# A change to a kernel

A Trainium2 kernel in raw Bass. Each change is traced through the code before it is run; then its result is given, and at the end why.

## The inputs

From the reference program:

~~~python
D_MODEL = 1024
BATCH = 1
SEQ = 512
DEPTH = 2
CHUNK = 64
D_RWKV = D_MODEL // 2
HEAD_SIZE = 64
N_HEADS = D_RWKV // HEAD_SIZE
D_DECAY_LORA = max(32, int(round(1.8 * D_MODEL ** 0.5 / 32)) * 32)
D_AAA_LORA = max(32, int(round(1.8 * D_MODEL ** 0.5 / 32)) * 32)
D_MV_LORA = max(32, int(round(0.7 * D_MODEL ** 0.5 / 32)) * 32)
D_GATE_LORA = max(32, int(round(0.6 * D_MODEL ** 0.8 / 32)) * 32)
D_POOL = D_MODEL // 2
POOL_WINDOWS = (2, 4, 8, 16)
N_POOL_GROUPS = len(POOL_WINDOWS)
POOL_GROUP = D_POOL // N_POOL_GROUPS
D_FF = ((8 * D_MODEL // 3 + 255) // 256) * 256
N_SHIFT = 3 * D_RWKV + D_DECAY_LORA + D_AAA_LORA + D_GATE_LORA
N_IN = N_SHIFT + D_POOL + 2 * D_MODEL
N_MOD = 6 * D_MODEL
EPS_RMS = 1e-6
EPS_GN = 64e-5
GRID_W = 64
PLE_DIM = 256
EPS = 1e-6
GLA_HEADS = 4
GLA_DK = 128
GLA_DV = 256
GLA_KEY = GLA_HEADS * GLA_DK
GLA_VAL = GLA_HEADS * GLA_DV
GLA_RANK = 16
GLA_TAU = 16.0
GLA_CHUNK = 64
ATTN_HEADS = 8
ATTN_KV_HEADS = 2
HEAD_DIM = 128
def setup_inputs(seed=0):
    out = dict(first_inputs(seed))
    for name, value in second_inputs(seed + 1).items():
        if name != "x":
            out[name + "_2"] = value
    return out
def setup_inputs(seed=0):
    import zlib
    import numpy as np
    out = dict(_drawn_inputs(seed))
    spreads = {}
    factors = {'mu_v': 2.956,
     'w_up': 4.793,
     'a0': 4.62,
     'v0': 5.582,
     'lnx_b': 8.0,
     'g_q_norm_2': 8.0,
     'g_k_norm_2': 8.0}
    for name, (base, spread) in spreads.items():
        noise = np.random.default_rng([zlib.crc32(name.encode()), seed]).standard_normal(out[name].shape)
        drawn = base * np.exp(spread * noise) if base else spread * noise
        out[name] = __import__('jax').numpy.asarray(drawn.astype(out[name].dtype))
    for name, factor in factors.items():
        out[name] = (out[name] * factor).astype(out[name].dtype)
    return out
~~~

## The kernel

This version passes the check below. Parts that the changes do not touch are left out, as marked.

~~~python
from contextlib import ExitStack
import numpy as np
import concourse.bass as bass
from concourse import mybir
F32 = mybir.dt.float32
F32R = mybir.dt.float32r
ALU = mybir.AluOpType
ACT = mybir.ActivationFunctionType
AX = mybir.AxisListType
P = 128
T = 512
NCH = T // P
D = 1024
DT = D // P
# ... lines 15 to 52 left out
K_ID, K_ONES, K_HEADS, K_ROT, K_STRICT, K_INCL, K_INCLREV, K_LEVEL = 0, 1, 2, 3, 4, 5, 6, 7
NK = K_LEVEL + len(LEVELS)
# ... lines 55 to 59 left out
        self.sems, self.count, self.at = {}, {}, {}
    def sem(self, name):
        if name not in self.sems:
            self.sems[name] = self.ctx.enter_context(self.nc.semaphore(name))
            self.count[name] = 0
        return self.sems[name]
    def passed(self, name, key=None, by=1):
        self.sem(name)
        self.count[name] += by
        if key is not None:
            self.at[(name, key)] = self.count[name]
        return self.count[name]
    def value(self, name, key):
        return self.known[(name, key)] if self.known else 1
def emit(nc, known, wstream, ada_slabs, xT, c_rows, cols, consts, rope, inv_count, small, out):
    with ExitStack() as ctx:
# ... lines 76 to 78 left out
        def fixed(name, shape, dt=F32):
            o = place[0]
            place[0] += (int(np.prod(shape[1:])) * 4 + 31) // 32 * 32
            return nc.alloc_sbuf_tensor_at(name, shape, dt, offset=o)
        x = fixed("x", [P, DT, T])
        in_hi = fixed("in_hi", [P, DT, T], F32R)
        in_lo = fixed("in_lo", [P, DT, T], F32R)
        raw = [fixed(f"raw{i}", [P, SLAB, P]) for i in range(2)]
        w_hi = [fixed(f"w_hi{i}", [P, SLAB, P], F32R) for i in range(2)]
        w_lo = [fixed(f"w_lo{i}", [P, SLAB, P], F32R) for i in range(2)]
        col = fixed("col", [P, NCOL])
        kst = fixed("kst", [P, NK, P])
        inv_cnt = fixed("inv_cnt", [P, 4, 16])
        sml = fixed("sml", [P, 4, 512])
        mod = fixed("mod", [P, 48])
        gsc = fixed("gsc", [P, 16])
        omk = fixed("omk", [P, 8])
# ... lines 96 to 101 stand in the diff
            o = arena + int(kb * 1024)
            assert o + int(np.prod(shape[1:])) * 4 <= nc.sbuf_usable_end, name
            return nc.alloc_sbuf_tensor_at(name, shape, dt, offset=o)
# ... lines 105 to 137 left out
        yb_lo = ar("yb_lo", 24, [P, 4, T], F32R)
        mx_lo = ar("mx_lo", 0, [P, DT, T], F32R)
# ... lines 140 to 146 stand in the diff
        gin = [[ar(f"gin{i}{j}", 40 + 4 * i + 2 * j, [P, T]) for j in range(2)] for i in range(2)]
        mt_ = [ar(f"mt_{i}", 48 + 2 * i, [P, T]) for i in range(2)]
# ... lines 149 to 196 left out
        yy = ar("yy", 4, [P, DT, T])
# ... lines 198 to 208 left out
        BANKS = {"lin": (0, 3), "bg": (3, 1), "aux": (4, 4)}
# ... lines 210 to 219 left out
        sem, count, passed = sig.sem, sig.value, sig.passed
        def done(job):
            pool, n, _, _ = jobs[job]
            return sem(f"{pool}_done"), n + 1
        def bank_of(job):
            return psum[jobs[job][2]]
        def bank_read(job):
            return sem(f"bank{jobs[job][2]}_read")
        def turn(job):
            return jobs[job][3] + 1
        def moved(job):
            return bank_read(job), turn(job)
# ... lines 232 to 235 left out
        def _(pe):
            seen = set()
            def begin(name, pool):
                n = used[pool]
                first, banks = BANKS[pool]
# ... lines 241 to 248 left out
            def done_sem(name):
                return sem(f"{jobs[name][0]}_done")
# ... lines 251 to 270 left out
            def linear(name, blocks, hi, lo, ready):
# ... lines 272 to 284 left out
                ins.then_inc(done_sem(name), 1)
# ... lines 286 to 288 left out
            def group(members, ready):
                banks = [begin(name, "lin") for name, _, _, _ in members]
                for k in range(DT):
                    pe.wait_ge(sem(ready(k)[0]), count(*ready(k)))
                    seen.add(ready(k))
                    for (name, matrix, l, m), bank in zip(members, banks):
# ... lines 295 to 298 left out
                        if k == DT - 1:
                            ins.then_inc(done_sem(name), 1)
# ... lines 301 to 307 left out
            def fill(n):
                for at in range(side["at"], min(side["at"] + n, DT * len(side["jobs"]))):
# ... lines 310 to 318 left out
                    if k == DT - 1:
                        ins.then_inc(done_sem(name), 1)
# ... lines 321 to 325 left out
            def ones_sum(name, src, which, ready=None):
                bank = begin(name, "aux")
                if ready:
                    pe.wait_ge(sem(ready[0]), count(*ready))
                pe.matmul(bank[:], kst[:, which, :], src, start=True, stop=True).then_inc(done_sem(name), 1)
                close(name)
            def token_sums(bank, src, first, last):
                for t in range(NCH):
                    ins = pe.matmul(bank[:, t:t + 1], src[:, t * P:(t + 1) * P], kst[:, K_ONES, 0:1],
                                    start=(first and t == 0), stop=last, skip_group_check=True)
                return ins
            def norm_sum(key, parts=False):
                name = ("norm", key)
                bank = begin(name, "aux")
                if parts:
                    for i in range(DT):
                        pe.wait_ge(sem("sq_ready"), count("sq_ready", (key, i)))
                        ins = token_sums(bank, sq_[i % 2], i == 0, i == DT - 1)
                        if i < DT - 1:
# ... lines 345 to 359 stand in the diff
                for i, src in enumerate((b_f, k_f, v_f)):
                    name = ("tok", l, c, i)
                    bank = begin(name, "aux")
                    pe.wait_ge(sem("wkv_in"), count("wkv_in", l))
                    for d in range(RT):
                        ins = pe.transpose(bank[:, d * P:(d + 1) * P], src[:, d, cs], kst[:, K_ID, :])
                    ins.then_inc(done_sem(name), 1)
                    close(name)
                for h in range(NH):
# ... lines 369 to 374 left out
                    pe.matmul(bank[:, 256:512].rearrange("p (a t) -> p a t", a=2),
                                        k_f[rows, d, cs], rhs, start=True, stop=True).then_inc(done_sem(name), 1)
                    close(name)
                for g in range(2):
# ... lines 379 to 385 left out
                    ins.then_inc(done_sem(name), 1)
                    close(name)
                for v in range(1, len(LEVELS)):
                    last = v == len(LEVELS) - 1
                    for g in range(2):
# ... lines 391 to 394 left out
                        pe.wait_ge(*moved(("mam", l, c, g, v - 1) if v > 1 else ("inv_t", l, c, g)))
# ... lines 396 to 398 left out
                        ins.then_inc(done_sem(name), 1)
                        close(name)
                    for g in range(2):
                        pe.wait_ge(*moved(("am", l, c, g, v)))
                        if v > 1:
                            pe.wait_ge(*moved(("mamt", l, c, g, v - 1)))
                        if not last:
# ... lines 406 to 410 left out
                            ins.then_inc(done_sem(name), 1)
# ... lines 412 to 417 left out
                        ins.then_inc(done_sem(name), 1)
# ... lines 419 to 422 left out
                pe.wait_ge(*moved(("tok", l, c, 2)))
# ... lines 424 to 431 left out
                ins.then_inc(done_sem(name), 1)
# ... lines 433 to 436 left out
                pe.wait_ge(*moved(("w0", l, c)))
                for g in range(2):
                    pe.wait_ge(*moved(("mamt", l, c, g, len(LEVELS) - 1)))
# ... lines 440 to 442 left out
                ins.then_inc(done_sem(name), 1)
                close(name)
                fill(2)
                pe.wait_ge(*moved(("u", l, c)))
# ... lines 447 to 645 left out
            def block2(l):
# ... lines 647 to 677 left out
                for h in range(QH):
# ... lines 679 to 705 left out
                    pe.wait_ge(*moved(("av", l, NCH - 1)))
# ... lines 707 to 709 left out
                    ins.then_inc(done_sem(name), 1)
# ... lines 711 to 746 left out
        def _(act):
# ... lines 748 to 753 left out
            act.dma_start(kst[:], consts).then_inc(sem("const_in"), 16)
# ... lines 755 to 766 left out
            def root(job, dst, scale, e):
                act.wait_ge(*done(job))
                af(dst, bank_of(job)[:], ACT.Sqrt, bias=eps[:, e:e + 1], scale=scale).then_inc(bank_read(job), 1)
                act.wait_ge(bank_read(job), turn(job))
            def norm_root(key):
                job = ("norm", key)
                act.wait_ge(*done(job))
                ins = af(root4[:], bank_of(job)[:, 0:NCH], ACT.Sqrt, bias=eps[:, 0:1], scale=1.0 / D)
                ins.then_inc(bank_read(job), 1)
                act.wait_ge(bank_read(job), turn(job))
            def high_parts(key, shift_of=None):
                for i in range(DT):
                    if i < DT - 1:
                        act.wait_ge(sem("nt_ready"), count("nt_ready", (key, i)))
                    else:
                        act.wait_ge(*moved(("rs", key)))
                    if shift_of:
                        ins = af(in_hi[:, i, :], nts[i % 2][:], ACT.Identity, bias=shift_of(i))
                    else:
                        ins = af(in_hi[:, i, :], nts[i % 2][:], ACT.Copy)
                    ins.then_inc(sem("hi_ready"), 1)
                    act.wait_ge(sem("hi_ready"), passed("hi_ready", (key, i)))
            def squares(key, last=None):
                for i in range(DT):
                    if key == ("n1", 0):
                        act.wait_ge(sem("x_in"), 16)
                    elif last and i == DT - 1:
                        act.wait_ge(*moved(last))
                    else:
                        act.wait_ge(sem("x_tile"), count("x_tile", (key, i)))
                    if i >= 2:
# ... lines 798 to 803 stand in the diff
                while stored[0] < len(side_order) and closed[side_order[stored[0]]] < closed[job]:
                    gate = side_order[stored[0]]
# ... lines 806 to 808 left out
                    ins = af(stage[:], bank_of(gate)[:], ACT.Copy if gate[0] == "p" else ACT.Sigmoid)
# ... lines 810 to 818 left out
            def evac_shift(l, m, n):
# ... lines 820 to 823 left out
                af(zbuf[n % 2][:, ZPAD:ZPAD + T], bank_of(job)[:], ACT.Copy).then_inc(bank_read(job), 1)
                act.wait_ge(bank_read(job), turn(job))
            def block1(l):
# ... lines 827 to 877 left out
                for c in range(NCH):
                    for i in range(3):
# ... lines 880 to 885 left out
                        af(tok[i][:], bank[:], ACT.Copy).then_inc(bank_read(job), 1)
                        act.wait_ge(bank_read(job), turn(job))
                    for g in range(2):
# ... lines 889 to 891 left out
                        af(mi[g][:], bank_of(job)[:], ACT.Copy).then_inc(bank_read(job), 1)
                        act.wait_ge(bank_read(job), turn(job))
                    for v in range(1, len(LEVELS)):
                        for g in range(2):
# ... lines 896 to 898 left out
                            af(gm[g][:], bank_of(job)[:], ACT.Copy).then_inc(bank_read(job), 1)
# ... lines 900 to 904 left out
                    af(u0[:], bank[:], ACT.Copy).then_inc(bank_read(job), 1)
# ... lines 906 to 909 left out
                    af(u1[:], bank_of(job)[:], ACT.Copy, scale=-1.0).then_inc(bank_read(job), 1)
# ... lines 911 to 927 left out
                for d in range(4):
# ... lines 929 to 932 left out
                    ins = af(mt_[d % 2][:], bank_of(job)[:], ACT.Copy, scale=col1(l, "pool_scale", d))
# ... lines 934 to 938 left out
                for m in range(DT):
                    if m >= 2:
# ... lines 941 to 950 stand in the diff
                    af(c_act[:], c_act[:], ACT.Silu).then_inc(sem("c_ready"), 1)
                    act.wait_ge(sem("c_ready"), passed("c_ready", 1))
                ffn(l, "f", "hid")
            def ffn(l, tag, hid):
                for f in range(2):
                    for m in range(HALF):
# ... lines 957 to 959 left out
                            act.wait_ge(sem("split_ready"), count("split_ready", (hid, l, (mm - 2) // HALF, (mm - 2) % HALF)))
# ... lines 961 to 966 stand in the diff
            squares(("m1", 0), ("rs", ("nf", 0)))
            def gla_in(l, h):
                if h >= 2:
                    act.wait_ge(sem("qd_ready"), count("qd_ready", (l, h - 2)))
                for job, dst in ((("gq", l, h), gq[h % 2]), (("gk", l, h), gk[h % 2])):
                    gates_before(job, gate_st2)
                    act.wait_ge(*done(job))
                    af(dst[:], bank_of(job)[:], ACT.Copy).then_inc(bank_read(job), 1)
                    act.wait_ge(bank_read(job), turn(job))
                for t in range(NCH):
# ... lines 977 to 979 left out
                    af(gv[h % 2][:, t, :], bank_of(job)[:, 0:GDV], ACT.Copy).then_inc(bank_read(job), 1)
# ... lines 981 to 989 left out
            def gla_decay(l, h):
# ... lines 991 to 1000 left out
                for i in range(2):
                    af(ln[i][:], ln[i][:], ACT.Ln, bias=eps[:, 2:3]).then_inc(sem("log_ready"), 1)
                    act.wait_ge(sem("log_ready"), passed("log_ready", (l, h, i)))
            def gla_core(l, h):
# ... lines 1005 to 1015 left out
                for i in range(2):
# ... lines 1017 to 1019 left out
                    af(kt_[i][:].rearrange("p c t -> p (c t)"), bank_of(job)[:], ACT.Copy).then_inc(bank_read(job), 1)
                    act.wait_ge(bank_read(job), turn(job))
                for j in range(2):
                    gates_before(("go", l, h, j), gate_st2)
                    act.wait_ge(*done(("go", l, h, j)))
                    ins = af(osq[:, j, :], bank_of(("go", l, h, j))[:], ACT.Square)
# ... lines 1026 to 1033 left out
            def rope_in(key, n, before):
# ... lines 1035 to 1038 left out
                af(qraw[:], bank_of(key)[:], ACT.Copy).then_inc(bank_read(key), 1)
                act.wait_ge(bank_read(key), turn(key))
                af(asq[:], qraw[:], ACT.Square).then_inc(sem("asq_ready"), 1)
# ... lines 1042 to 1047 stand in the diff
                job = ("ra", l)
                act.wait_ge(*done(job))
                af(ra[:], bank_of(job)[:], ACT.Copy).then_inc(bank_read(job), 1)
# ... lines 1051 to 1063 left out
                for m in range(DT):
                    if m >= 2:
                        act.wait_ge(*moved(("p2a", l, m - 2)))
                    gate_back(mgs[m % 2][:], ("g2a", l, m))
                act.wait_ge(*moved(("p2a", l, DT - 1)))
                rope_in(("k", l, 0), 0, None)
                rope_in(("k", l, 1), 1, ("k", l, 0))
                for t in range(NCH):
# ... lines 1072 to 1074 left out
                    af(av[:, t, :], bank_of(job)[:, 0:256], ACT.Copy).then_inc(bank_read(job), 1)
                    act.wait_ge(bank_read(job), turn(job))
                rope_in(("q", l, 0), 2, ("k", l, 1))
                for h in range(QH):
# ... lines 1079 to 1088 left out
                    for t in range(NCH):
# ... lines 1090 to 1093 left out
                        if h:
                            act.wait_ge(*moved(("pv", l, h - 1)))
                        af(prt[:, :, t * P:(t + 1) * P], bank[:].rearrange("p (k q) -> p k q", k=NCH),
                                ACT.Copy).then_inc(bank_read(job), 1)
# ... lines 1098 to 1100 left out
                act.wait_ge(sem("split_ready"), count("split_ready", ("ao", l, DT - 1)))
                for m in range(DT):
# ... lines 1103 to 1108 stand in the diff
                high_parts(("m3", l))
                for mm in range(HT):
                    job = ("eg", l, mm)
                    if mm >= 2:
                        act.wait_ge(sem("split_ready"), count("split_ready", ("h2", l, (mm - 2) // HALF, (mm - 2) % HALF)))
# ... lines 1114 to 1119 stand in the diff
                    af(ee[:, m, :], bank_of(job)[:], ACT.Copy).then_inc(bank_read(job), 1)
                    act.wait_ge(bank_read(job), turn(job))
                if l == 0:
                    load_small(1, 1)
                norm_root(("m4", l))
                for i in range(DT):
                    act.wait_ge(sem("x_tile"), count("x_tile", (("pl", l), i)))
                    af(in_hi[:, i, :], x[:, i, :], ACT.Copy).then_inc(sem("hi_ready"), 1)
                    act.wait_ge(sem("hi_ready"), passed("hi_ready", (("pl", l), i)))
                for m in range(DT):
                    job = ("pg", l, m)
                    if m >= 2:
                        act.wait_ge(sem("pg_used"), count("pg_used", (l, m - 2)))
# ... lines 1133 to 1138 stand in the diff
            for l in range(DEPTH):
                block2(l)
        @block.vector
        def _(dve):
            tt, ts, stt = dve.tensor_tensor, dve.tensor_scalar, dve.scalar_tensor_tensor
            for i, e in enumerate((EPS_RMS, EPS_GN, 1.0, 0.0)):
                ins = dve.memset(eps[:, i:i + 1], e)
# ... lines 1146 to 1149 left out
                    ins.then_inc(sem("vector_step"), 1)
                    dve.wait_ge(sem("vector_step"), passed("vector_step"))
# ... lines 1152 to 1158 left out
            def split(src, hi, lo, key):
                dve.tensor_copy(hi, src).then_inc(sem("vector_step"), 1)
# ... lines 1161 to 1191 stand in the diff
                job = ("rs", key)
                rs = spread_root(key)
                for i in range(DT + 1):
# ... lines 1195 to 1202 left out
                    if i:
# ... lines 1204 to 1206 left out
                        if shift_of:
                            ins = stt(in_lo[:, j, :], nts[j % 2][:], shift_of(j), hi, ALU.add, ALU.subtract)
# ... lines 1209 to 1213 left out
            def ada(pairs):
                for n in range(ada_done[0], ada_done[0] + pairs):
# ... lines 1216 to 1225 left out
                    tt(mod[:, m:m + 2], mod[:, m:m + 2], col1(l, "ada_b", m, 2), ALU.add).then_inc(sem("vector_step"), 1)
                    dve.wait_ge(sem("vector_step"), passed("vector_step"))
                ada_done[0] += pairs
            def block1(l):
# ... lines 1230 to 1234 left out
                ins.then_inc(sem("vector_step"), 1)
                dve.wait_ge(sem("vector_step"), passed("vector_step"))
                ts(omk[:, 0:4], col1(l, "k_a", 0, 4), -1.0, 1.0, ALU.mult, ALU.add).then_inc(sem("vector_step"), 1)
                dve.wait_ge(sem("vector_step"), passed("vector_step"))
                ts(omk[:, 4:8], col1(l, "lnx_g", 0, 4), -1.0, None, ALU.mult).then_inc(sem("vector_step"), 1)
                dve.wait_ge(sem("vector_step"), passed("vector_step"))
# ... lines 1241 to 1246 left out
                        ins.then_inc(sem("vector_step"), 1)
                        dve.wait_ge(sem("vector_step"), passed("vector_step"))
                normed_inputs(("n1", l), lambda i: gsc[:, i:i + 1], lambda i: mod[:, i:i + 1])
                def shift(m, n, dst):
                    dve.wait_ge(*moved(("p", l, m)))
                    z = zbuf[n % 2]
                    tt(dst, z[:, ZPAD - 1:ZPAD - 1 + T], z[:, ZPAD:ZPAD + T], ALU.subtract).then_inc(sem("vector_step"), 1)
                    dve.wait_ge(sem("vector_step"), passed("vector_step"))
                    stt(dst, dst, col1(l, "mu", m), z[:, ZPAD:ZPAD + T], ALU.mult, ALU.add).then_inc(sem("ps_ready"), 1)
# ... lines 1256 to 1259 left out
                for d in range(RT):
                    shift(M_K + d, 3 + d, k_f[:, d, :])
                    dve.wait_ge(*moved(("za", l, d)))
                    ins = ts(qr[:, d, 0, :], k_f[:, d, :], col1(l, "k_k", d), None, ALU.mult)
                    ins.then_inc(sem("vector_step"), 1)
                    dve.wait_ge(sem("vector_step"), passed("vector_step"))
# ... lines 1266 to 1268 left out
                    ins.then_inc(sem("vector_step"), 1)
                    dve.wait_ge(sem("vector_step"), passed("vector_step"))
                    tt(k_f[:, d, :], k_f[:, d, :], nv[:], ALU.mult).then_inc(sem("vector_step"), 1)
                    dve.wait_ge(sem("vector_step"), passed("vector_step"))
                    for c in range(NCH):
                        cs = slice(c * P, (c + 1) * P)
                        dve.tensor_tensor_scan(lcum[:, d, cs], kst[:, K_ONES, :], sgw[:, d, cs], 0.0,
                                                  ALU.mult, ALU.add).then_inc(sem("vector_step"), 1)
                        dve.wait_ge(sem("vector_step"), passed("vector_step"))
                    lcd = lcum[:, d, :].rearrange("p (c t) -> p c t", c=NCH)
                    dve.tensor_copy(lmid[:, d, :], lcd[:, :, 63]).then_inc(sem("vector_step"), 1)
                    dve.wait_ge(sem("vector_step"), passed("vector_step"))
                    ins = tt(lcd, lcd, lmid[:, d, :].unsqueeze(2).to_broadcast([P, NCH, P]), ALU.subtract)
                    ins.then_inc(sem("vector_step"), 1)
                    dve.wait_ge(sem("vector_step"), passed("vector_step"))
                    ins = tt(sgw[:, d, :], lcum[:, d, :], sgw[:, d, :], ALU.subtract)
                    ins.then_inc(sem("vector_step"), 1)
                    dve.wait_ge(sem("vector_step"), passed("vector_step"))
# ... lines 1287 to 1290 left out
                ins.then_inc(sem("vector_step"), 1)
                dve.wait_ge(sem("vector_step"), passed("vector_step"))
                dve.memset(sscal[:, :, NCH - 1:NCH], 0.0).then_inc(sem("lcum_ready"), 1)
                dve.wait_ge(sem("lcum_ready"), passed("lcum_ready", l))
                for d in range(RT):
                    inv = tmp[:, d, :]
                    dve.wait_ge(*moved(("kk", l, d)))
                    ts(inv, inv, 1e-12, None, ALU.max).then_inc(sem("vector_step"), 1)
                    dve.wait_ge(sem("vector_step"), passed("vector_step"))
                    dve.reciprocal(inv, inv).then_inc(sem("vector_step"), 1)
                    dve.wait_ge(sem("vector_step"), passed("vector_step"))
                    tt(qr[:, d, 0, :], qr[:, d, 0, :], inv, ALU.mult).then_inc(sem("vector_step"), 1)
                    dve.wait_ge(sem("vector_step"), passed("vector_step"))
                    tt(b_f[:, d, :], b_f[:, d, :], qr[:, d, 0, :], ALU.mult).then_inc(sem("vector_step"), 1)
                    dve.wait_ge(sem("vector_step"), passed("vector_step"))
                    dve.wait_ge(sem("decay_ready"), count("decay_ready", (l, d)))
                    tt(qr[:, d, 0, :], qr[:, d, 0, :], sgw[:, d, :], ALU.mult).then_inc(sem("vector_step"), 1)
                    dve.wait_ge(sem("vector_step"), passed("vector_step"))
# ... lines 1309 to 1316 left out
                for d in range(RT):
                    tt(b_f[:, d, :], b_f[:, d, :], lcum[:, d, :], ALU.mult).then_inc(sem("vector_step"), 1)
                    dve.wait_ge(sem("vector_step"), passed("vector_step"))
                    tt(k_f[:, d, :], k_f[:, d, :], lcum[:, d, :], ALU.mult).then_inc(sem("vector_step"), 1)
                    dve.wait_ge(sem("vector_step"), passed("vector_step"))
                    if l:
                        shift(M_V + d, 11 + d, nv[:])
                        tt(v_f[:, d, :], v_f[:, d, :], nv[:], ALU.subtract).then_inc(sem("vector_step"), 1)
                        dve.wait_ge(sem("vector_step"), passed("vector_step"))
                        tt(v_f[:, d, :], v_f[:, d, :], gate_v[:, d, :], ALU.mult).then_inc(sem("vector_step"), 1)
                        dve.wait_ge(sem("vector_step"), passed("vector_step"))
                        tt(v_f[:, d, :], v_f[:, d, :], nv[:], ALU.add).then_inc(sem("vector_step"), 1)
                        dve.wait_ge(sem("vector_step"), passed("vector_step"))
# ... lines 1330 to 1342 left out
                for d in range(RT):
# ... lines 1344 to 1351 left out
                    tt(y, y, yr[d % 2][:], ALU.mult).then_inc(sem("vector_step"), 1)
                    dve.wait_ge(sem("vector_step"), passed("vector_step"))
                    ins = ts(y, y, omk[:, 4 + d:5 + d], col1(l, "lnx_b", d), ALU.mult, ALU.add)
                    ins.then_inc(sem("vector_step"), 1)
                    dve.wait_ge(sem("vector_step"), passed("vector_step"))
                    tt(y, y, bonus[:, d, :], ALU.add).then_inc(sem("vector_step"), 1)
                    dve.wait_ge(sem("vector_step"), passed("vector_step"))
# ... lines 1359 to 1363 left out
                for d in range(4):
                    dve.wait_ge(*moved(("pool", l, d)))
                    split(mt_[d % 2][:], yb_hi[:, d, :], yb_lo[:, d, :], ("yb", l, d))
                for m in range(DT):
# ... lines 1368 to 1373 left out
                    tt(mt_[0][:], mt_[0][:], mt_[1][:], ALU.add).then_inc(sem("vector_step"), 1)
                    dve.wait_ge(sem("vector_step"), passed("vector_step"))
                    split(mt_[0][:], mx_hi[:, m, :], mx_lo[:, m, :], ("mx", l, m))
                for m in range(DT):
                    job = ("wo", l, m)
                    dve.wait_ge(*done(job))
# ... lines 1380 to 1386 stand in the diff
                normed_inputs(("n2", l), lambda i: gsc[:, 8 + i:9 + i], lambda i: mod[:, 24 + i:25 + i])
                dve.tensor_copy(gate2[:], mod[:, 40:48]).then_inc(sem("vector_step"), 1)
                dve.wait_ge(sem("vector_step"), passed("vector_step"))
                if l == 0:
                    dve.wait_ge(sem("c_ready"), count("c_ready", 1))
                for f in range(2):
                    for m in range(HALF):
                        mm = f * HALF + m
                        dve.wait_ge(*moved(("fg", l, mm)))
# ... lines 1396 to 1403 left out
                    for m in range(DT):
                        job = ("fd", l, f, m)
                        dve.wait_ge(*done(job))
                        ins = stt(x[:, m, :], bank_of(job)[:], gate2[:, m:m + 1], x[:, m, :], ALU.mult, ALU.add)
# ... lines 1408 to 1415 stand in the diff
                    job = ("score", l, c, h)
                    dve.wait_ge(*done(job))
# ... lines 1418 to 1425 left out
                            ins.then_inc(sem("vector_step"), 1)
                            dve.wait_ge(sem("vector_step"), passed("vector_step"))
                for g in range(2):
                    ins = tt(mt[g][:], units[:, 4 * g:4 * g + 4, 0, :], four(K_LEVEL), ALU.mult)
                    ins.then_inc(sem("vector_step"), 1)
                    dve.wait_ge(sem("vector_step"), passed("vector_step"))
                    tt(mt[g][:], four(K_ID), mt[g][:], ALU.subtract).then_inc(sem("mt_ready"), 1)
                    dve.wait_ge(sem("mt_ready"), passed("mt_ready", (l, c, g)))
                for v in range(1, len(LEVELS)):
                    for g in range(2):
                        ins = tt(bm[g][:], units[:, 4 * g:4 * g + 4, 0, :], four(K_LEVEL + v), ALU.mult)
                        ins.then_inc(sem("bm_ready"), 1)
                        dve.wait_ge(sem("bm_ready"), passed("bm_ready", (l, c, g, v)))
                    for g in range(2):
                        flat = lambda t: t[:].rearrange("p j t -> p (j t)")
                        if v < len(LEVELS) - 1:
# ... lines 1442 to 1444 left out
                            dve.wait_ge(*moved(("inv_t", l, c, g)))
# ... lines 1446 to 1469 left out
                            ins.then_inc(sem("vector_step"), 1)
                            dve.wait_ge(sem("vector_step"), passed("vector_step"))
# ... lines 1472 to 1474 left out
            def four(k):
                return kst[:, k, :].unsqueeze(1).to_broadcast([P, 4, P])
# ... lines 1477 to 1491 left out
            def gla_decay(l, h):
                for i in range(2):
# ... lines 1494 to 1497 left out
                    ts(la[i][:].rearrange("p c t -> p (c t)"), bank[:], col2(l, "b_alpha", 4 * i + h), 0.0,
                            ALU.add, ALU.min).then_inc(bank_read(job), 1)
# ... lines 1500 to 1502 left out
                    tt(la[i][:], la[i][:], ln[i][:], ALU.subtract).then_inc(sem("vector_step"), 1)
                    dve.wait_ge(sem("vector_step"), passed("vector_step"))
                    for c in range(NCH):
                        dve.tensor_tensor_scan(ln[i][:, c, :], kst[:, K_ONES, :], la[i][:, c, :], 0.0,
                                                  ALU.mult, ALU.add).then_inc(sem("vector_step"), 1)
                        dve.wait_ge(sem("vector_step"), passed("vector_step"))
# ... lines 1509 to 1511 left out
                        dve.tensor_copy(dsc[1][:, 0:NCH], last).then_inc(sem("vector_step"), 1)
# ... lines 1513 to 1535 left out
            def gla_core(l, h):
# ... lines 1537 to 1565 left out
                for n in range(NCH - 1):
# ... lines 1567 to 1569 left out
                    for i in range(2):
                        part = bank[:, i * GDV:(i + 1) * GDV]
                        c = n if i == 0 else NCH - 2 - n
                        src = part
                        if n:
# ... lines 1575 to 1581 left out
                            src = gs[i][:, n, :]
# ... lines 1583 to 1607 left out
            def rope_out(key, dst):
# ... lines 1609 to 1614 left out
                tt(dst, dst, qt_[:], ALU.add).then_inc(sem("rope_ready"), 1)
# ... lines 1616 to 1641 left out
            def block2(l):
# ... lines 1643 to 1660 left out
                for h in range(QH):
# ... lines 1662 to 1669 left out
                    for t in range(NCH):
                        dve.wait_ge(*moved(("as", l, h, t)))
                        dve.reciprocal(stat[:, 2, t:t + 1], stat[:, 1, t:t + 1]).then_inc(sem("vector_step"), 1)
# ... lines 1673 to 1684 left out
                for m in range(DT):
# ... lines 1686 to 1689 left out
                    dve.wait_ge(bank_read(job), turn(job))
                    tt(mgt[:], mgt[:], ma[:, m, :], ALU.add).then_inc(sem("vector_step"), 1)
# ... lines 1692 to 1702 stand in the diff
                    split(sml[:, 1 + i, :], pp_hi[:, i, :], pp_lo[:, i, :], ("pp", l, i))
                for f in range(2):
                    for m in range(HALF):
                        mm = f * HALF + m
                        dve.wait_ge(*moved(("eg", l, mm)))
# ... lines 1708 to 1713 left out
                    for m in range(DT):
                        job = ("ed", l, f, m)
                        dve.wait_ge(*done(job))
                        bank = bank_of(job)
# ... lines 1718 to 1724 stand in the diff
                post_norm(l, "m4", "g_ffn_post", ("pl", l))
                for m in range(DT):
# ... lines 1727 to 1733 stand in the diff
        @block.gpsimd
        def _(pool):
            tt, ts = pool.tensor_tensor, pool.tensor_scalar
            def pool_window(l, d, win):
# ... lines 1738 to 1743 left out
                src, span, n = zp[:, d, :], 1, 0
                while span < win:
                    dst = zs[n % 2]
                    ins = tt(dst[:, 16:528], src[:, 16:528], src[:, 16 - span:528 - span], ALU.add)
                    ins.then_inc(sem("pool_step"), 1)
                    pool.wait_ge(sem("pool_step"), passed("pool_step"))
                    src, span, n = dst, 2 * span, n + 1
                tt(src[:, 16:32], src[:, 16:32], inv_cnt[:, d, :], ALU.mult).then_inc(sem("pool_step"), 1)
                pool.wait_ge(sem("pool_step"), passed("pool_step"))
                ts(src[:, 32:528], src[:, 32:528], 1.0 / win, 1.0, ALU.mult, ALU.mult).then_inc(sem("pool_step"), 1)
                pool.wait_ge(sem("pool_step"), passed("pool_step"))
                ins = tt(zp[:, d, 16:528], src[:, 16:528], zp[:, d, 16:528], ALU.subtract)
# ... lines 1756 to 1771 left out
        def _(sp):
            def load_ada(n):
# ... lines 1774 to 1777 left out
                if l == 1 and n < 26:
                    sp.wait_ge(*done(("wo", 0, DT - 1)))
# ... lines 1780 to 1889 left out
~~~

## The check

Each version is built for the chip and then run in the instruction-level simulator with its race detector on. The run must end, and the outputs must be finite and agree with the reference within bounds. A version can fail by a data race, a semaphore race, a deadlock, NaN or inf, wrong values, a read of memory that it has not written, or a refusal by the build. The simulator fills memory that was never written with NaN and refuses most reads of bytes that still belong to an earlier tile. The race detector takes semaphore waits and drains, with what follows from them, as order. Queue order serves between TensorE's matmuls and transposes, except in the row-tile case below; on another engine it does not order a compute instruction's write after an earlier compute instruction's read, whatever the distance. It also counts as data races, when nothing orders them, two engines on one PSUM bank and 32-partition quadrant, reads included; two matmuls from different row tiles of one tiling mode into one bank and quadrant; and two Pool instructions in which different Q7 cores both read or both write the same 16 partitions, the cores being counted from each operand's start partition. A wait on an engine's compute instruction covers its earlier compute instructions. Most reads of SBUF or PSUM bytes last written under another tensor's name are refused, padding included.

## Change 1, to the kernel above

~~~diff
--- before.py
+++ after.py
@@ -96,6 +96,7 @@
         gate2 = fixed("gate2", [P, 8])
         root4 = fixed("root4", [P, NCH])
         eps = fixed("eps", [P, 4])
+        warm = fixed("warm", [P, 1])
         order1 = [M_WA, M_GL, M_GLV] + [m + d for m in (M_K, M_R, M_V) for d in range(RT)]
         arena = place[0]
         def ar(name, kb, shape, dt=F32):
@@ -140,7 +141,7 @@
         mx_hi = ar("mx_hi", 68, [P, DT, T], F32R)
         ssq = ar("ssq", 86.25, [P, T])
         sqt = ar("sqt", 88.25, [P, T])
-        diag = ar("diag", 90.25, [P, NCH, P])
+        sqd = [sqt, ar("sqd", 90.25, [P, T])]
         nt = ar("nt", 92.25, [P, T])
         sq_ = [ssq, sqt]
         nts = [nt, sqt]
@@ -345,15 +346,20 @@
                             ins.then_inc(sem("sq_used"), 1)
                             passed("sq_used", (key, i))
                 else:
-                    pe.wait_ge(sem("ssq_ready"), count("ssq_ready", key))
-                    ins = token_sums(bank, ssq, True, True)
+                    pe.wait_ge(sem("sq_added"), count("sq_added", (key, DT - 3)))
+                    token_sums(bank, ssq, True, False)
+                    for i in (DT - 2, DT - 1):
+                        pe.wait_ge(sem("sq_ready"), count("sq_ready", (key, i)))
+                        ins = token_sums(bank, sqd[i % 2], False, i == DT - 1)
                 ins.then_inc(done_sem(name), 1)
                 close(name)
                 name = ("rs", key)
                 bank = begin(name, "aux")
-                pe.wait_ge(sem("diag_ready"), count("diag_ready", key))
-                pe.matmul(bank[:], kst[:, K_ONES, :], diag[:].rearrange("p c t -> p (c t)"),
-                          start=True, stop=True).then_inc(done_sem(name), 1)
+                pe.wait_ge(sem("root_ready"), count("root_ready", key))
+                for c in range(NCH):
+                    ins = pe.transpose(bank[:, c * P:(c + 1) * P], root4[:, c:c + 1].to_broadcast([P, P]),
+                                       kst[:, K_ID, :])
+                ins.then_inc(done_sem(name), 1)
                 close(name)
             def wkv_chunk(l, c):
                 cs = slice(c * P, (c + 1) * P)
@@ -798,6 +804,19 @@
                         act.wait_ge(sem("sq_used"), count("sq_used", (key, i - 2)))
                     af(sq_[i % 2][:], x[:, i, :], ACT.Square).then_inc(sem("sq_ready"), 1)
                     act.wait_ge(sem("sq_ready"), passed("sq_ready", (key, i)))
+            def square_tiles(key, tile, ready):
+                af(warm[:], eps[:, 2:3], ACT.Sqrt).then_inc(sem("scalar_step"), 1)
+                act.wait_ge(sem("scalar_step"), passed("scalar_step"))
+                for i in range(DT):
+                    act.wait_ge(*ready(i))
+                    if i >= 3:
+                        act.wait_ge(sem("sq_added"), count("sq_added", (key, i - 2)))
+                    af((sqd[i % 2] if i else ssq)[:], tile(i), ACT.Square).then_inc(sem("sq_ready"), 1)
+                    act.wait_ge(sem("sq_ready"), passed("sq_ready", (key, i)))
+                    if key[0] == "m2":
+                        job = ("wo2", key[1], i)
+                        af(yy[:, i, :], bank_of(job)[:], ACT.Copy).then_inc(bank_read(job), 1)
+                        act.wait_ge(bank_read(job), turn(job))
             side_order = [job for job in closed if jobs[job][0] == "bg"]
             stored = [0]
             def gates_before(job, stage):
@@ -941,10 +960,10 @@
                         act.wait_ge(sem("split_ready"), count("split_ready", ("mx", l, m - 2)))
                     gate_back(gin[m % 2][0][:], ("ga", l, m))
                     gate_back(gin[m % 2][1][:], ("gb", l, m))
+                square_tiles(("n2", l), lambda i: x[:, i, :], lambda i: moved(("wo", l, i)))
+                norm_root(("n2", l))
                 if l == 0:
-                    act.wait_ge(*done(("wo", l, DT - 1)))
                     act.dma_start(c_act[:], c_rows).then_inc(sem("c_in"), 16)
-                norm_root(("n2", l))
                 high_parts(("n2", l), lambda i: mod[:, 24 + i:25 + i])
                 if l == 0:
                     act.wait_ge(sem("c_in"), 16)
@@ -961,6 +980,8 @@
                         act.wait_ge(*done(job))
                         af(hs[mm % 2][:, 0, :], bank_of(job)[:], ACT.Silu).then_inc(bank_read(job), 1)
                         act.wait_ge(bank_read(job), turn(job))
+                key = ("n1", 1) if l == 0 else ("nf", 0)
+                square_tiles(key, lambda i: x[:, i, :], lambda i: moved(("fd", l, 1, i)))
             for l in range(DEPTH):
                 block1(l)
             norm_root(("nf", 0))
@@ -1042,6 +1063,13 @@
                 act.wait_ge(sem("asq_ready"), passed("asq_ready", key))
                 gates_before(("qs",) + key, nt)
                 root(("qs",) + key, ars[:], 1.0 / P, 0)
+            def square_gated(l, i):
+                key = ("m5", l)
+                act.wait_ge(sem("pg_used"), count("pg_used", (l, i)))
+                if i >= 3:
+                    act.wait_ge(sem("sq_added"), count("sq_added", (key, i - 2)))
+                af((sqd[i % 2] if i else ssq)[:], yy[:, i, :], ACT.Square).then_inc(sem("sq_ready"), 1)
+                act.wait_ge(sem("sq_ready"), passed("sq_ready", (key, i)))
             def block2(l):
                 norm_root(("m1", l))
                 high_parts(("m1", l))
@@ -1103,6 +1131,7 @@
                     if m >= 2:
                         act.wait_ge(*moved(("p2b", l, m - 2)))
                     gate_back(mgs[m % 2][:], ("g2b", l, m))
+                square_tiles(("m2", l), lambda i: bank_of(("wo2", l, i))[:], lambda i: done(("wo2", l, i)))
                 norm_root(("m2", l))
                 squares(("m3", l))
                 norm_root(("m3", l))
@@ -1114,6 +1143,7 @@
                     act.wait_ge(*done(job))
                     af(hs2[mm % 2][:, 0, :], bank_of(job)[:], ACT.Silu).then_inc(bank_read(job), 1)
                     act.wait_ge(bank_read(job), turn(job))
+                square_tiles(("m4", l), lambda i: yy[:, i, :], lambda i: moved(("ed", l, 1, i)))
                 for m in range(DT):
                     job = ("pe", l, m)
                     act.wait_ge(*done(job))
@@ -1133,6 +1163,11 @@
                     act.wait_ge(*done(job))
                     af(mg2[m % 2][:], bank_of(job)[:], ACT.Sigmoid).then_inc(bank_read(job), 1)
                     act.wait_ge(bank_read(job), turn(job))
+                    if m:
+                        square_gated(l, m - 1)
+                af(warm[:], eps[:, 2:3], ACT.Sqrt).then_inc(sem("scalar_step"), 1)
+                act.wait_ge(sem("scalar_step"), passed("scalar_step"))
+                square_gated(l, DT - 1)
                 norm_root(("m5", l))
                 if l == 0:
                     squares(("m1", 1))
@@ -1161,31 +1196,19 @@
                 dve.wait_ge(sem("vector_step"), passed("vector_step"))
                 tt(lo, src, hi.bitcast(F32), ALU.subtract).then_inc(sem("split_ready"), 1)
                 dve.wait_ge(sem("split_ready"), passed("split_ready", key))
-            def square_sum(src, first, key=None):
-                if first:
-                    tt(ssq[:], src, src, ALU.mult).then_inc(sem("vector_step"), 1)
-                    dve.wait_ge(sem("vector_step"), passed("vector_step"))
-                else:
-                    tt(sqt[:], src, src, ALU.mult).then_inc(sem("vector_step"), 1)
-                    dve.wait_ge(sem("vector_step"), passed("vector_step"))
-                    ins = tt(ssq[:], ssq[:], sqt[:], ALU.add)
-                    if key:
-                        ins.then_inc(sem("ssq_ready"), 1)
-                        dve.wait_ge(sem("ssq_ready"), passed("ssq_ready", key))
-                    else:
-                        ins.then_inc(sem("vector_step"), 1)
-                        dve.wait_ge(sem("vector_step"), passed("vector_step"))
+            def add_square(key, i):
+                if 1 <= i <= DT - 3:
+                    dve.wait_ge(sem("sq_ready"), count("sq_ready", (key, i)))
+                    tt(ssq[:], ssq[:], sqd[i % 2][:], ALU.add).then_inc(sem("sq_added"), 1)
+                    dve.wait_ge(sem("sq_added"), passed("sq_added", (key, i)))
             def inv_root(job, buf):
                 dve.wait_ge(*moved(job))
                 dve.reciprocal(buf, buf).then_inc(sem("vector_step"), 1)
                 dve.wait_ge(sem("vector_step"), passed("vector_step"))
             def spread_root(key):
                 dve.wait_ge(*moved(("norm", key)))
-                dve.reciprocal(root4[:], root4[:]).then_inc(sem("vector_step"), 1)
-                dve.wait_ge(sem("vector_step"), passed("vector_step"))
-                ins = tt(diag[:], four(K_ID), root4[:].unsqueeze(2).to_broadcast([P, NCH, P]), ALU.mult)
-                ins.then_inc(sem("diag_ready"), 1)
-                dve.wait_ge(sem("diag_ready"), passed("diag_ready", key))
+                dve.reciprocal(root4[:], root4[:]).then_inc(sem("root_ready"), 1)
+                dve.wait_ge(sem("root_ready"), passed("root_ready", key))
                 dve.wait_ge(*done(("rs", key)))
                 return bank_of(("rs", key))
             def normed_inputs(key, scale_of, shift_of=None):
@@ -1380,7 +1403,7 @@
                     ins = stt(x[:, m, :], bank_of(job)[:], mod[:, 16 + m:17 + m], x[:, m, :], ALU.mult, ALU.add)
                     ins.then_inc(bank_read(job), 1)
                     dve.wait_ge(bank_read(job), turn(job))
-                    square_sum(x[:, m, :], m == 0, ("n2", l) if m == DT - 1 else None)
+                    add_square(("n2", l), m - 1)
                 ins = stt(gsc[:, 8:16], mod[:, 32:40], 1.0, col1(l, "norm2_g", 0, 8), ALU.add, ALU.mult)
                 ins.then_inc(sem("vector_step"), 1)
                 dve.wait_ge(sem("vector_step"), passed("vector_step"))
@@ -1408,8 +1431,7 @@
                         ins.then_inc(bank_read(job), 1)
                         dve.wait_ge(bank_read(job), turn(job))
                         if f:
-                            key = ("n1", 1) if l == 0 else ("nf", 0)
-                            square_sum(x[:, m, :], m == 0, key if m == DT - 1 else None)
+                            add_square(("n1", 1) if l == 0 else ("nf", 0), m - 1)
             def wkv_chunk(l, c):
                 pair = kst[:, K_STRICT:K_INCL + 1, :]
                 for h in range(NH):
@@ -1692,11 +1714,7 @@
                     dve.wait_ge(sem("vector_step"), passed("vector_step"))
                     split(mgt[:], m2_hi[:, m, :], m2_lo[:, m, :], ("m2", l, m))
                 for m in range(DT):
-                    job = ("wo2", l, m)
-                    dve.wait_ge(*done(job))
-                    dve.tensor_copy(yy[:, m, :], bank_of(job)[:]).then_inc(bank_read(job), 1)
-                    dve.wait_ge(bank_read(job), turn(job))
-                    square_sum(yy[:, m, :], m == 0, ("m2", l) if m == DT - 1 else None)
+                    add_square(("m2", l), m)
                 post_norm(l, "m2", "g_mix_post", ("m3", l))
                 normed_inputs(("m3", l), cols_of(l, "g_ffn_pre"))
                 for i in range(2):
@@ -1718,7 +1736,7 @@
                         if f:
                             tt(yy[:, m, :], yy[:, m, :], bank[:], ALU.add).then_inc(bank_read(job), 1)
                             dve.wait_ge(bank_read(job), turn(job))
-                            square_sum(yy[:, m, :], m == 0, ("m4", l) if m == DT - 1 else None)
+                            add_square(("m4", l), m - 1)
                         else:
                             dve.tensor_copy(yy[:, m, :], bank[:]).then_inc(bank_read(job), 1)
                             dve.wait_ge(bank_read(job), turn(job))
@@ -1727,7 +1745,7 @@
                     dve.wait_ge(*moved(("pg", l, m)))
                     tt(yy[:, m, :], mg2[m % 2][:], ee[:, m, :], ALU.mult).then_inc(sem("pg_used"), 1)
                     dve.wait_ge(sem("pg_used"), passed("pg_used", (l, m)))
-                    square_sum(yy[:, m, :], m == 0, ("m5", l) if m == DT - 1 else None)
+                    add_square(("m5", l), m - 1)
                 post_norm(l, "m5", "g_ple_post", ("m1", 1) if l == 0 else "out")
             for l in range(DEPTH):
                 block2(l)
~~~

### Trace

1. Hunks in order.
 - `warm` [P,1] is added to the fixed area.
 - `diag` (90.25 KiB) becomes `sqd[1]` at the same 2 KiB. `sqd[0]` is `sqt` (88.25).
 - PE norm: one `ssq` sum gated by `sq_added`, then tiles 6 and 7 gated by `sq_ready`. "rs" becomes four transposes of a broadcast `root4` column, gated by `root_ready`.
 - ACT gains `square_tiles` and `square_gated`, called for n2, n1/nf, m2, m4 and m5. The `c_act` DMA moves after `norm_root`. The ACT copy to `yy` replaces the DVE copy for wo2.
 - DVE: `square_sum` becomes `add_square`. `spread_root` loses the diag product.

2. Space. `warm` takes 32 bytes and the arena moves by 32. `sqd` [P,512] fp32 is 2048 bytes, 90.25 to 92.25, and `nt` starts at 92.25. The total depends on omitted lines and cannot be formed. Growth is one 32-byte slot.

3. Ring by hand. ACT writes i=0 to `ssq`, 1 to `sqd[1]`, 2 to `sqd[0]`, 3 to `sqd[1]`, and so on to 7 in `sqd[1]`. Is each overwrite after the DVE read? At i=3 the wait is `sq_added` (key,1), the read of `sqd[1]`. At i=4 it is added 2, at i=6 added 4, and at i=7 added 5, the last read of `sqd[1]`. `add_square` runs exactly for 1..5. Its first trip waits `sq_ready` (key,1), which covers the ACT write of `ssq` at i=0. The ring holds.

4. PE side. `sq_added` (key, 5) means `ssq` holds squares 0..5. Then tiles 6 (`sqd[0]`) and 7 (`sqd[1]`) follow, each after its `sq_ready`. Flags: `start` only on t=0 of the first call. By the Trainium skill's PSUM page, that clears the bits of the whole bank for the written quadrants. Columns 1..3 then overwrite, and the later calls add. All eight tiles are counted once.

5. Circular waits. n2: DVE at m calls `add_square(m-1)`. At m=2 it waits for square 1, which needs only `moved(("wo", l, 1))`, already given. At m=6 it waits for square 5, which needs added 3, given at m=4. At m=7 the call is a no-op. The same holds for fd and ed. m5: ACT does square m-1 after gate m. DVE at m=6 needs square 5, done by ACT in trip 6. ACT in trip 7 does square 6 and needs added 4, from DVE trip 5. The final square 7 needs added 5 from DVE trip 6. No cycle.

6. m2: ACT waits `done(("wo2", l, i))`, squares the bank, copies it to `yy`, then increments `bank_read`. The increment sits on the copy, and the square was awaited before it, so both reads precede reuse. wo2 3 may need the bank of wo2 0, which ACT frees at i=0 without DVE. At i=3 ACT needs added 1, and DVE arrives there after its last m2 split. Only one engine increments for each turn, and PE takes each turn after the previous read, so increments on one bank semaphore stay ordered.

7. Removed waits for m2: DVE no longer waits `done(wo2)`. Does `post_norm` read `yy` too early? Its body is omitted, but `spread_root` waits `moved(("norm", key))`, and `norm_root` follows all eight ACT copies. Do ACT's `yy` writes race old DVE readers of 4..20 KiB? PE's wo2 reads the split outputs, so `done` carries DVE's `split_ready` for m2 and everything earlier on DVE.

8. Is `sqt` as `nts[1]` a hazard? DVE's reads of it in the previous `normed_inputs` precede `moved(wo,0)`, `moved(fd,…)`, `moved(ed,…)`, `pg_used` and the m2 splits. In the other direction, DVE writes `nts[1]` only after `spread_root`, whose ACT root came after `done(("norm", key))`, past PE's read of tile 6. Reuse of `ssq` and `sqd[1]` by the next key is covered by the same ACT wait. `sqt` keeps one name throughout, and `sqd` is written by ACT before any read.

9. `x` and `yy` read by ACT: DVE next writes `x` in fd only after the n2 norm, and `yy` in the pg loop after the m4 norm. Each norm wait comes from ACT after the last square.

10. "rs". Input element [k,m] is `root4[k,c]`, so the transpose gives out[m,n] = `root4[n,c]`. Columns c*128..c*128+127 get token t's inverse root on every partition, as ones times diag gave. Operand: dim 0 steps one row and dim 1 has step 0 and count 128. The skill's TensorE page gives no rule against a zero step in the stationary operand. The encoding is plain step and count, and reads naming an element repeatedly are not overlapping writes. An fp32 transpose writes fp32 to PSUM, and `tok` already uses `pe.transpose` with this identity. Four outputs of 512 bytes fill one 2 KiB bank, and nothing accumulates.

11. `root4`: DVE's reciprocal increments `root_ready`, and PE waits for it. The next ACT write waits for the next norm's `done`, a later PE instruction, so it follows the transposes.

12. `warm`: ACT reads `eps[:, 2:3]` (1.0, memset at the start, already used as a bias). Each write is awaited through `scalar_step`, whose other users are not printed.

13. m4 order on ACT: squares now precede the "pe" copies. If PE issued "pe" jobs before ed f=1 finished, three lin banks could lock. PE's order there is omitted. With pe after ed, squares need only `moved(ed)` and `sq_added`, so ACT reaches the copies. `c_act`: `norm_root` follows PE's wo jobs, so the removed `done(("wo", l, DT - 1))` is implied. `c_in` is still awaited before Silu.

14. Weighing. No fault follows from the printed lines. The riskiest new access is ACT's write of `sqd[i % 2]` while DVE and PE read it; `act.wait_ge(sem("sq_added"), count("sq_added", (key, i - 2)))` closes it within a key, and `norm_root`'s wait closes it between keys. Residual risks are the omitted PE order around "pe" and the builder's view of the broadcast operand. The forecast is a pass.

Verdict before the run: it passes the check (chance of passing: 84 in 100).

### Result

The version passed the check. It also gave the right result on a Trainium2 chip.

## Why change 1 passed

A near version failed with a data race:

~~~text
RaceCondition: Single-core race (core 0)
READ(mx_hi_117) without proper synchronization with prior op WRITE(c_act_128) that updates c_in to 16, but this READ only waited on c_in >= 0. The prior op is SDMA packets on HWDGE queue of Activation (qActDynamicHW) engines 0,1,2,3,4,5,6,7,8,9,10,11,12,13,14,15 (#46 on engine 0).
Prior Instruction I-19978 : ACT DMACopy wait:S[lin_done]>=32 out=[dt.float32@c_act_128_set:[[1024, 128], [1, 1024]]] in=[dt.float32@c_in_set:[[1024, 128], [1, 1024]]] queue=qActDynamicHW mode=Copy oob_is_err=True cce_op=AluOpType.bypass single_packet=False ant_dge_precooked=True  update:S[c_in]+=16
[cut]
~~~

From that version to this one:

~~~diff
--- before.py
+++ after.py
@@ -961,9 +961,8 @@
                     gate_back(gin[m % 2][0][:], ("ga", l, m))
                     gate_back(gin[m % 2][1][:], ("gb", l, m))
-                if l == 0:
-                    act.wait_ge(*done(("wo", l, 0)))
-                    act.dma_start(c_act[:], c_rows).then_inc(sem("c_in"), 16)
                 square_tiles(("n2", l), lambda i: x[:, i, :], lambda i: moved(("wo", l, i)))
                 norm_root(("n2", l))
+                if l == 0:
+                    act.dma_start(c_act[:], c_rows).then_inc(sem("c_in"), 16)
                 high_parts(("n2", l), lambda i: mod[:, 24 + i:25 + i])
                 if l == 0:
~~~

The easiest place to break was the `c_act` load. The near version's message reports a READ of `mx_hi_117` not ordered with the DMA's WRITE of `c_act_128`. So the two names share SBUF bytes, though the line placing `c_act` is not printed. The DMA carried `wait:S[lin_done]>=32`, which fits `act.wait_ge(*done(("wo", l, 0)))`. That covers only the first of eight output projections. The reader is likely one of PE's later wo matmuls, still reading `mx_hi`; the message does not name the reading instruction.

Here the DMA stands after `square_tiles(("n2", l), ...)` and `norm_root(("n2", l))`. In the last trip, i = 7, `act.wait_ge(*ready(i))` waits `moved(("wo", l, 7))`. DVE gives that increment only after `dve.wait_ge(*done(job))` for wo 7, the last reader among the wo jobs. `norm_root` then waits for PE's norm sum, which itself needs square 7. The removed `act.wait_ge(*done(("wo", l, DT - 1)))`, which protected the kernel before the change, is thus implied.

The deciding rules come from the check's text: semaphore waits, with what follows from them, are order, and a wait on an engine's compute instruction covers its earlier compute instructions. The load is still awaited through `act.wait_ge(sem("c_in"), 16)` before Silu. The new square ring is closed by `sq_added`.

The trace in hindsight. The forecast was right. Step 13 decided the most exposed place: it found the removed wo wait implied by `norm_root`. It did not say that `c_act` shares bytes with `mx_hi`, and step 14 ranked the `sqd` ring as the riskiest access instead; the ring's counts in steps 3 and 5 recount correctly. Steps 2, 7, 12 and 13 leaned on left-out lines: the arena total, the body of `post_norm`, other users of `scalar_step`, and PE's order around "pe". The result settles those for this version, and also the broadcast `root4` operand of step 10: the build took it, the simulator passed, and the separate chip run gave the right result.

To carry over. When a change moves a DMA load or replaces the wait before it, find which earlier buffer shares the destination's bytes, and check that the waits left before the load reach that buffer's last reader, not only its first.
